# A change to a kernel

A Trainium2 kernel in raw Bass. Each change is traced through the code before it is run; then its result is given, and at the end why.

## The inputs

From the reference program:

~~~python
D_MODEL = 1024
BATCH = 1
SEQ = 2048
DEPTH = 1
GDN_HEAD_DIM = 128
GDN_WIDTH = D_MODEL // 2
GDN_HEADS = GDN_WIDTH // GDN_HEAD_DIM
GDN_CONV = 4
CHUNK = 64
SC_WIDTH = D_MODEL - GDN_WIDTH
SC_GROUPS = 8
SC_CONV = 3
MIX_WIDTH = GDN_WIDTH + SC_WIDTH
IN_COLS = 4 * GDN_WIDTH + 2 * GDN_HEADS + 3 * SC_WIDTH
N_MEM = 256
XATTN_HEADS = 4
XATTN_HEAD_DIM = D_MODEL // XATTN_HEADS
D_FF = ((8 * D_MODEL + 3 * 256 - 1) // (3 * 256)) * 256
EPS = 1e-6
kernel_name = "hybrid_gdn_shortconv_memxattn_block"
_drawn_inputs = setup_inputs
def setup_inputs(seed: int = 0) -> dict:
    key = jax.random.key(seed)
    ks = jax.random.split(key, 24)
    f32 = jnp.float32
    L = DEPTH
    def dense(k, fan_in, shape):
        return jax.random.normal(k, shape, f32) * (fan_in ** -0.5)
    def gain(k, n):
        return 1.0 + 0.02 * jax.random.normal(k, (L, n), f32)
    dt = jnp.exp(jax.random.uniform(ks[5], (L, GDN_HEADS), f32, np.log(1e-3), np.log(1e-1)))
    return {
        "x": jax.random.normal(ks[0], (BATCH, SEQ, D_MODEL), f32),
        "mem": jax.random.normal(ks[1], (BATCH, N_MEM, D_MODEL), f32),
        "norm_mix_g": gain(ks[2], D_MODEL),
        "w_in": dense(ks[3], D_MODEL, (L, D_MODEL, IN_COLS)),
        "conv_qkv_w": dense(ks[4], GDN_CONV, (L, GDN_CONV, 3 * GDN_WIDTH)),
        "a_log": jnp.log(jax.random.uniform(ks[6], (L, GDN_HEADS), f32, 1.0, 16.0)),
        "dt_bias": dt + jnp.log(-jnp.expm1(-dt)),
        "gdn_norm_g": gain(ks[7], GDN_HEAD_DIM),
        "conv_sc_w": dense(ks[8], SC_CONV, (L, SC_CONV, SC_WIDTH)),
        "sc_norm_g": gain(ks[9], SC_WIDTH),
        "w_out": dense(ks[10], MIX_WIDTH, (L, MIX_WIDTH, D_MODEL)),
        "norm_x_g": gain(ks[11], D_MODEL),
        "norm_mem_g": gain(ks[12], D_MODEL),
        "w_xq": dense(ks[13], D_MODEL, (L, D_MODEL, D_MODEL)),
        "w_xk": dense(ks[14], D_MODEL, (L, D_MODEL, D_MODEL)),
        "w_xv": dense(ks[15], D_MODEL, (L, D_MODEL, D_MODEL)),
        "w_xo": dense(ks[16], D_MODEL, (L, D_MODEL, D_MODEL)),
        "norm_ffn_g": gain(ks[17], D_MODEL),
        "w_gate": dense(ks[18], D_MODEL, (L, D_MODEL, D_FF)),
        "w_up": dense(ks[19], D_MODEL, (L, D_MODEL, D_FF)),
        "w_down": dense(ks[20], D_FF, (L, D_FF, D_MODEL)),
        "norm_final_g": 1.0 + 0.02 * jax.random.normal(ks[21], (D_MODEL,), f32),
    }
def setup_inputs(seed=0):
    import zlib
    import numpy as np
    out = dict(_drawn_inputs(seed))
    spreads = {}
    factors = {'gdn_norm_g': 7.845,
     'sc_norm_g': 4.825,
     'norm_x_g': 8.0,
     'norm_mem_g': 8.0,
     'norm_ffn_g': 4.748,
     'norm_final_g': 2.747}
    for name, (base, spread) in spreads.items():
        noise = np.random.default_rng([zlib.crc32(name.encode()), seed]).standard_normal(out[name].shape)
        drawn = base * np.exp(spread * noise) if base else spread * noise
        out[name] = __import__('jax').numpy.asarray(drawn.astype(out[name].dtype))
    for name, factor in factors.items():
        out[name] = (out[name] * factor).astype(out[name].dtype)
    return out
~~~

## The kernel

This version passes the check below. Parts that the changes do not touch are left out, as marked.

~~~python
import concourse.bass as bass
from concourse import mybir
from contextlib import ExitStack
f32 = mybir.dt.float32
f32r = mybir.dt.float32r
ACT = mybir.ActivationFunctionType
ALU = mybir.AluOpType
AX = mybir.AxisListType
P = 128
SEQ = 2048
D = 1024
KT = D // P
HALF = 1024
NHALF = SEQ // HALF
TT = HALF // P
CH = 512
# ... lines 17 to 19 left out
N_MEM = 256
# ... lines 21 to 23 left out
FF = 2816
NPAIR = FF // (2 * P)
EPS = 1e-6
LEVELS = 7
MEM_UNITS = 3 * KT
QKVZ_UNITS = 4 * NH
MIX_UNITS = 3 * 4
# ... lines 31 to 66 stand in the diff
N_VECTOR = sum(on_vector(m) for m in range(DOWN_PARTS))
FFN_UNITS = SPLITS * NF + DOWN_PARTS - N_VECTOR
FFN_LOADS = (NF + 2 * ((DOWN_PARTS + 3) // 4), NF + 2 * ((DOWN_PARTS + 2) // 4))
ATT_UNITS = 8 * HP
# ... lines 71 to 76 left out
PREP = {n: i for i, n in enumerate(
# ... lines 78 to 83 left out
GD = {n: i + 1 for i, n in enumerate(
    "copy sum a neg min bmin w1 wm eq mx rc l1 l2 l3 sp g b1 b2 gc gl fd nb nn".split())}
GATE_DVE = len(GD)
GATE_ACT = 6
CONV_OUT = [1 + g // 4 for g in range(6)]
CONV_OUT_PER = [2, 2, 1, 1]
# ... lines 90 to 96 stand in the diff
X_ACT = dict(p4=0, p6=1, p8=2, p9=3, p10=4, p12=5, p14=6, p15=7)
PRODUCTS = [("g1", "b21"), ("g0", "b11"), ("s1", "t1"), ("s2", "t2"), ("s4", "b22"), ("u1", "t4"),
            ("s3", "t3")]
JOINS = 7
# ... lines 101 to 107 left out
COMBINED = {n: i + 1 for i, n in enumerate(
# ... lines 109 to 120 left out
def block_kernel(nc, x, mem, w_units, w_ab, conv_w, sc_w, a_log, dt_bias, gdn_g, sc_g,
                 g_mix, g_mem, g_x, g_ffn, g_fin, out):
    ctx = ExitStack()
    with ctx:
        cursor = [16512]
        def sb(name, shape, dt=f32, at=None):
            size = 4
            for s in shape[1:]:
                size *= s
            size = (size + 31) // 32 * 32
            if at is None:
                at = cursor[0]
                cursor[0] += size
            else:
                at, at_list = at[0], at
                at_list[0] += size
            assert at + size <= 229344, (name, at + size)
            return nc.alloc_sbuf_tensor_at(name, shape, dt, offset=at)
# ... lines 139 to 149 left out
        gain = sb("gain", [P, D])
# ... lines 151 to 164 left out
        act_hi_at = cursor[0]
        act_hi = sb("act_hi", [P, KT, HALF], f32r)
        act_lo_at = cursor[0]
        act_lo = sb("act_lo", [P, KT, HALF], f32r)
        w_hi_at = cursor[0]
# ... lines 170 to 172 left out
        w_lo_at = cursor[0]
# ... lines 174 to 176 left out
        raw_at = cursor[0]
        raw = [sb(f"raw{i}", [P, D]) for i in range(3)]
        overlay = cursor[0]
        prep_raw = raw[0:2] + [sb(f"prep_raw{i}", [P, D], at=[overlay + 24576 + i * 4096])
# ... lines 181 to 186 left out
        temps = cursor[0]
        h_at = temps - 32768
        xn = sb("xn", [P, 2, D])
        z = [overlay + 32768]
# ... lines 191 to 193 left out
        ab_t = sb("ab_t", [P, HALF], at=[overlay])
        mem_in = sb("mem_in", [P, 2, D], at=[overlay + 8192])
        product = sb("product", [P, 4, D], at=[overlay])
        heads = [[sb(f"heads_{n}{i}", [P, 2, D], f32r, at=[at]) for i, at in enumerate(places)]
                 for n, places in (("hi", (w_hi_at, overlay + 16384)),
                                   ("lo", (w_lo_at, overlay + 24576)))]
        junk = sb("junk", [P, D], at=[overlay + 16384])
        junk_x = [sb("junk_x1", [P, D], at=[raw_at + 8192]), sb("junk_x2", [P, D], at=[raw_at + 4096])]
        mix_even_hi = sb("mix_even_hi", [P, 2, HALF], f32r, at=[act_hi_at])
        mix_even_lo = sb("mix_even_lo", [P, 2, HALF], f32r, at=[act_hi_at + 8192])
# ... lines 204 to 210 stand in the diff
        sc_u = sb("sc_u", [P, 2 + HALF], at=z)
        sc_acc = sb("sc_acc", [P, 2, CH], at=z)
        sc_y = sb("sc_y", [P, 2, CH], at=z)
        qk = sb("qk", [P, 2, 2, NH, P], at=z)
# ... lines 215 to 241 left out
        pp = sb("pp", [P, 2, 2, N_MEM], at=[raw_at + 8192])
# ... lines 243 to 246 left out
        tail = temps + 8192
        extra = overlay + 16384
        def halves(name, shape, hi_at, lo_at):
            return (sb(name + "_hi", shape, f32r, at=[hi_at]), sb(name + "_lo", shape, f32r, at=[lo_at]))
        operand = {n: halves("op_" + n, [P, 4, CH], a, b) for n, a, b in
                   (("t1", act_hi_at, act_hi_at + 8192), ("b22", act_hi_at + 16384, act_hi_at + 24576),
                    ("b21", act_lo_at, act_lo_at + 8192), ("b11", act_lo_at + 16384, act_lo_at + 24576),
                    ("t2", w_hi_at, w_lo_at), ("t4", w_hi_at + 8192, w_lo_at + 8192),
                    ("t3", overlay, overlay + 8192))}
        gu_raw = [raw[0:2], [sb(f"gu_raw{i}", [P, D], at=[temps + i * 4096]) for i in range(2)]]
        sums = {n: sb("sum_" + n, [P, CH], at=[extra + i * 2048])
                for i, n in enumerate(("s1", "s2", "s4", "s3"))}
        part = [halves(f"part{i}", [P, CH], a, a + 2048) for i, a in
                enumerate((extra + 8192, extra + 12288, raw_at + 8192, tail, tail + 4096, tail + 8192,
# ... lines 261 to 292 stand in the diff
        PS = ctx.enter_context(nc.psum_tensor("PS", [P, 8, 512], f32))
        qkvz_d = nc.dram_tensor("qkvz_d", [4, NH, P, SEQ], f32, kind="Internal").ap()
        att_d = nc.dram_tensor("att_d", [2 * ATT_UNITS // 2, P, D], f32, kind="Internal").ap()
        gc_d = nc.dram_tensor("gc_d", [SEQ // P, NH * P], f32, kind="Internal").ap()
        h_d = nc.dram_tensor("h_d", [TT, P, D], f32, kind="Internal").ap()
        a_d = nc.dram_tensor("a_d", [NPAIR * 7, P, CH], f32, kind="Internal").ap()
        t_d = nc.dram_tensor("t_d", [NF, P, D], f32, kind="Internal").ap()
        mix_d = nc.dram_tensor("mix_d", [KT, P, SEQ], f32, kind="Internal").ap()
        S = {}
# ... lines 302 to 325 left out
        sems("prod_full combined copied silu_ready joined a_made s_made a_stored0 a_stored1")
# ... lines 327 to 367 left out
        def down_hi_count(half, m):
            before = sum(on_vector(i) for i in range(m)) + 1
            return half * (NF + N_VECTOR) + NF + before
        def down_lo_count(half, m):
            before = sum(on_vector(i) for i in range(m)) + 1
            return half * HALF_COMBINED + HALF_COMBINED - N_VECTOR + before
        def down_prods(half, s, p=3):
            return half * HALF_PRODS + NF * SPLITS + 4 * s + p + 1
        def added(half, count):
            return half * (NF * JOINS + DOWN_JOINS) + NF * JOINS + count
        def prods(half, j, s, k):
            return half * HALF_PRODS + j * 2 * SPLITS + s * SPLITS + k + 1
# ... lines 380 to 396 left out
        def h_loads(half, i):
            return (half * (H_LOADS + 1) + i) * 16
        def part_source(s, k):
            src = PRODUCTS[k][0]
# ... lines 401 to 431 left out
        def prep_halves(item):
            kind, i = item[0], int(item[1:])
            if kind == "k":
                src = PS[:, i % 2, 0:N_MEM]
# ... lines 436 to 458 left out
        def norm_no(half, which, t):
            return 2 + NORM_ORDER.index((half, which)) * TT + t
# ... lines 461 to 468 left out
        def newton(pool, no, par):
            col = {k: v[:, par:par + 1] for k, v in stat.items()}
# ... lines 471 to 474 left out
            pool.tensor_tensor(col["u"], col["y"], col["y"], ALU.mult).then_inc(own, 1)
            pool.wait_ge(own, no * 4 + 1)
            pool.tensor_tensor(col["w"], col["u"], col["t"], ALU.mult).then_inc(own, 1)
# ... lines 478 to 481 left out
            pool.tensor_tensor(col["r"], col["v"], col["y"], ALU.mult).then_inc(own, 1)
# ... lines 483 to 539 left out
        def part_lo(pool, half, j, s, k):
            hi, lo = part[k]
# ... lines 542 to 544 left out
        def down_lo(pool, half, m):
            hi, lo = down_part[m]
# ... lines 547 to 634 left out
        def squares(act, half, m, par, first=False):
# ... lines 636 to 820 left out
        def prep_hi(act, item):
            act.wait_ge(S["pr_full"], PREP[item] + 1)
            src, hi, lo = prep_halves(item)
            if item[0] == "p":
                i = int(item[1:])
                act.wait_ge(S[f"pr_stored{i % 4}"], i // 4 * 16)
                act.activation(hi[:, 0:CH], src[:, 0:CH], ACT.Copy).then_inc(S["pr_hi"], 1)
            else:
                act.activation(hi, src, ACT.Copy).then_inc(S["pr_hi"], 1)
# ... lines 830 to 903 left out
        def part_hi(act, half, j, s, k, first=False):
# ... lines 905 to 911 left out
            if not first:
                act.wait_ge(S["prod_full"], prods(half, j, s, k) - SPLITS)
# ... lines 914 to 918 left out
                    down_hi(act, half, m)
        def down_hi(act, half, m):
            if m % 4 < 2:
# ... lines 922 to 931 stand in the diff
            def silu(n, i):
                act.wait_ge(S["joined"], of_f(half, j, s, JOINS, n))
                act.activation(copied[s][i][:, :], copied[s][i][:, :], ACT.Silu)\
                    .then_inc(S["silu_ready"], 1)
            for k in range(SPLITS):
                if k == 1:
                    act.wait_ge(S["prod_full"], prods(half, j, s, 1))
# ... lines 939 to 945 left out
        def gates_dve(dve, half, late):
# ... lines 947 to 949 left out
            count = [(0, GD["b2"], GD["fd"])[late]]
            def step(name, op, wait_act=0):
                if count[0]:
                    dve.wait_ge(own, d + count[0])
# ... lines 954 to 956 left out
                count[0] += 1
                assert GD.get(name, count[0]) == count[0], (name, count[0])
            g = {k: v[:, :, :] for k, v in G.items()}
            if late == 1:
# ... lines 961 to 963 left out
                step("fd", lambda: dve.tensor_tensor(g["t1"], g["t0"], g["gc"], ALU.subtract))
                return
            if late == 2:
                step("nb", lambda: dve.tensor_tensor(g["nbeg"], g["beta"], g["egc"], ALU.mult), 6)
                step("nn", lambda: dve.tensor_scalar(g["nbeg"], g["nbeg"], -1.0, None, ALU.mult))
                assert count[0] == GATE_DVE
# ... lines 970 to 975 left out
            step("sum", lambda: dve.tensor_tensor(gate_ab[:, :, :], gate_ab[:, :, :],
                                                  parts[:, :, 0:2 * NH], ALU.add))
# ... lines 978 to 996 left out
        def conv_dve(dve, R, j, u, c, g, ci):
# ... lines 998 to 1007 left out
            for i in (1, 2):
                dve.wait_ge(S["conv_step"], k + i)
                dve.scalar_tensor_tensor(acc, ci[:, c * CH + i:c * CH + i + CH], tap(i), acc,
                                         ALU.mult, ALU.add).then_inc(S["conv_step"], 1)
            dve.wait_ge(S["conv_step"], k + 3)
            dve.scalar_tensor_tensor(acc, ci[:, c * CH + 3:c * CH + 3 + CH], tap(3), acc,
                                     ALU.mult, ALU.add).then_inc(S["conv_ready"], 1)
# ... lines 1015 to 1073 left out
        def sc_tap(dve, R, j, c, i):
            w = scw[:, bass.ds(j, 1), i:i + 1].rearrange("p n k -> p (n k)")
            src = sc_u[:, c * CH + i:c * CH + i + CH]
# ... lines 1077 to 1109 left out
        def chunk_dve(dve, half, m, par, j, first, last):
# ... lines 1111 to 1115 left out
            for step in STEPS:
# ... lines 1117 to 1126 left out
                if step == "a1t":
# ... lines 1128 to 1135 left out
                    dve.tensor_tensor(Xm[:, :, :], over_heads(ident[:, :]), r4(bank(2)),
                                      ALU.subtract).then_inc(S["x_ready"], 1)
# ... lines 1138 to 1147 left out
                if step[0] == "x":
                    dve.wait_ge(S["xy_full"], n * 6 + l)
                    dve.wait_ge(S["x_ready"], n * LEVELS + l)
                    dve.tensor_tensor(
                        odd_blocks(Xm[:, :, :], l), odd_blocks(Xm[:, :, :], l),
                        bank(4)[:, 0:NH * P // 2].rearrange("p (m c) -> p m c", c=1 << l),
                        ALU.subtract).then_inc(S["x_ready"], 1)
# ... lines 1155 to 1200 left out
                if step == "o":
# ... lines 1202 to 1205 left out
                    dve.tensor_scalar(ost["t"][:, :], ost["ss"][:, :], 1.0 / HD, EPS, ALU.mult,
                                      ALU.add).then_inc(S["ost_ready"], 1)
                    dve.wait_ge(S["kv_full"], n + 1)
                    dve.wait_ge(S["s_ready"], n * 4)
                    for hh in range(NH):
                        dve.scalar_tensor_tensor(
                            state[:, hh, :], state[:, hh, :],
                            G["elast"][:, bass.ds(m, 1), hh:hh + 1].rearrange("p n h -> p (n h)"),
                            r4(bank(3))[:, hh, :], ALU.mult, ALU.add).then_inc(S["s_ready"], 1)
# ... lines 1215 to 1222 left out
        def prep_lo(dve, item):
            src, hi, lo = prep_halves(item)
            if item[0] == "p":
# ... lines 1226 to 1228 left out
                dve.tensor_copy(hi[:, CH:D], src[:, CH:D]).then_inc(S["pr_lo"], 1)
            else:
                dve.wait_ge(S["pr_hi"], PREP[item] + 1)
                dve.tensor_tensor(lo, src, hi.bitcast(f32), ALU.subtract).then_inc(S["pr_lo"], 1)
# ... lines 1233 to 1257 left out
        def group_lo(dve, half, g):
            hi, lo = group_halves(g)
# ... lines 1260 to 1262 left out
        def x_sum(dve, half, name):
# ... lines 1264 to 1270 left out
            if kind == "t1":
                done("b11")
                dve.wait_ge(S["xn_ready"], norm_no(half, 2, p + 4) + 1)
                dst, a, b = left[:, 0:CH], right[:, 0:CH], left[:, 0:CH]
            elif kind == "t3":
                made("t1")
                dst, a, b = right[:, 0:CH], right[:, CH:D], right[:, 0:CH]
            elif kind == "t2":
                done("b22")
                made("t3")
                dst, a, b = right[:, CH:D], right[:, CH:D], left[:, 0:CH]
            else:
                done("b21")
                made("t2")
                dst, a, b = left[:, CH:D], left[:, CH:D], right[:, CH:D]
            dve.tensor_tensor(dst, a, b, ALU.subtract).then_inc(S["combined"], 1)
        def weight_sums(dve, half, j, s, first=False):
# ... lines 1288 to 1304 left out
        def joins(dve, half, j, s):
            buf = copied[s]
            def join(n, dst, a, k, earlier=0):
                dve.wait_ge(S["prod_full"], prods(half, j, s, k))
                if earlier:
                    dve.wait_ge(S["joined"], of_f(half, j, s, JOINS, earlier))
                dve.tensor_tensor(buf[dst][:, :], buf[a][:, :], bank(k), ALU.add)\
                    .then_inc(S["joined"], 1)
# ... lines 1313 to 1322 left out
        def gate_up_dve(dve, half, j, s, following):
# ... lines 1324 to 1326 left out
            for i in range(2):
                c = 2 * (1 - i)
                dve.wait_ge(S["silu_ready"], of_f(half, j, s, 2, 2 - i))
                dve.wait_ge(S["joined"], of_f(half, j, s, JOINS, (5, 7)[i]))
# ... lines 1331 to 1335 left out
        def row_sums(dve, half, j, s):
            one, two = copied
            def total(k, dst, a, b, op):
                if k > 1:
                    dve.wait_ge(S["s_made"], s_count(half, j, k - 1))
                dve.tensor_tensor(dst[:, :], a[:, :], b[:, :], op).then_inc(S["s_made"], 1)
            dve.wait_ge(S["a_made"], of_f(half, j, s, 2, 2))
            if s == 0:
                total(1, one[3], one[0], one[2], ALU.subtract)
            else:
                total(2, two[3], one[2], two[2], ALU.add)
                dve.wait_ge(S["a_stored0"], rows_stored(half, j + 1, 0))
                total(3, one[3], two[2], one[3], ALU.subtract)
                total(4, two[1], two[0], one[3], ALU.subtract)
        def column_sums(dve, j):
# ... lines 1351 to 1354 left out
                     (second[:, 1, :], second[:, 1, :], first[:, 0, :]),
                     (second[:, 0, :], second[:, 1, :], second[:, 0, :])]
            for i, (dst, a, b) in enumerate(steps):
                if i > 0:
# ... lines 1359 to 1379 stand in the diff
            dve.tensor_tensor(dst, dst, src, ALU.add).then_inc(S["joined"], 1)
        def vector_lo(dve, half, m):
            hi, lo = down_part[m]
            dve.wait_ge(S["copied"], down_hi_count(half, m))
            dve.tensor_tensor(flat(lo[:, :, :]), flat(down_raw[m % 4][:, :, :]),
                              flat(hi[:, :, :]).bitcast(f32), ALU.subtract)\
# ... lines 1386 to 1390 left out
        def sums_norm(pe, n, hi=sq_hi, b=6):
            pe.wait_ge(S["sql_ready"], n + 1)
            for i in range(2):
                nc.tensor.matmul(bank(b + i), ones_r[:, :], hflat(hi[:, i, :, :]),
# ... lines 1395 to 1578 left out
        def _(sp):
# ... lines 1580 to 1589 left out
            def load_gain(g, before):
                sp.wait_ge(S["xn_ready"], before)
                sp.dma_start(gain[:, :], g[0:1, :].broadcast_to([P, D])).then_inc(S["gain_in"], 16)
            sp.dma_start(mem_in[:, :, :], mem.rearrange("(t p) c -> p t c", p=P))\
                .then_inc(S["gain_in"], 16)
            sp.dma_start(gain[:, :], g_mem[0:1, :].broadcast_to([P, D])).then_inc(S["gain_in"], 16)
            def load_small():
                for dst, src in ((cw[:, :, :, :], conv_w), (scw[:, :, :], sc_w), (scg[:, :, :], sc_g),
# ... lines 1598 to 1600 left out
                    sp.dma_start(dst, src).then_inc(S["const_in"], 16)
                sp.wait_ge(S["const_made"], 9)
                sp.dma_start(raw[2][:, 0:KT * 8], w_ab).then_inc(S["const_in"], 16)
            def load_x(half, k):
                    sp.wait_ge(S["xn_ready"], half * (norm_no(0, 3, 2 * k + 1) + 1))
                    sp.dma_start(h[:, 2 * k:2 * k + 2, :], x[half * TT + 2 * k:half * TT + 2 * k + 2, :, :]
                                 .rearrange("n p c -> p n c")).then_inc(S[f"h_in{k}"], 16)
# ... lines 1608 to 1625 left out
            for half in range(NHALF):
# ... lines 1627 to 1633 left out
                def load_residual(k):
                    sp.dma_start(h[:, 2 * k:2 * k + 2, :],
                                 x[half * TT + 2 * k:half * TT + 2 * k + 2, :, :]
                                 .rearrange("n p c -> p n c")).then_inc(S[f"h_in{k}"], 16)
# ... lines 1638 to 1650 left out
                for i in range(ATT_UNITS):
                    if i == 10:
                        load_gain(g_ffn, norm_no(half, 2, 0))
                    load_att(half, i)
                def load_units(dst, sem, first):
                    for i in range(2):
                        sp.dma_start(dst[i][:, :], w_units[bass.ds(first + i, 1), :, :]
# ... lines 1658 to 1673 left out
                def store_rows(j, s, names):
                    for name, src in names:
                        sp.dma_start(a_d[bass.ds(j * 7 + ROWS.index(name), 1), :, :]
                                     .rearrange("n p c -> p (n c)"), src[:, :])\
                            .then_inc(S[f"a_stored{s}"], 16)
                def store_a(j, s):
                    made = of_f(half, j, s, 2, 2)
                    sums_done = s_count(half, j, 4 if s else 1)
                    one, two = copied
                    sp.wait_ge(S["a_made"], made)
                    store_rows(j, s, [("A12", two[0]), ("A22", two[2])] if s else [("A11", one[0])])
                    sp.wait_ge(S["s_made"], sums_done)
# ... lines 1686 to 1692 stand in the diff
                        source = t_d[2 * j + k, :, c * CH:(c + 1) * CH]
                    else:
                        c = int(col[2]) - 1
                        source = w_units[SRC_FFN + j * 6 + 4 + k, :, c * CH:(c + 1) * CH]
                    ready = S[f"raw_ready{m % 4}"] if m % 4 < 2 else S[PREP_RAW[m % 4]]
                    sp.dma_start(down_raw[m % 4][:, 0, :], source).then_inc(ready, 16)
                    sp.dma_start(down_raw[m % 4][:, 1, :], a_d[j * 7 + ROWS.index(row), :, :])\
                        .then_inc(ready, 16)
                def load_next_x(t):
                    sp.wait_ge(S[f"h_in{t % 4}"], x_loads(t) - 16)
                    sp.dma_start(x_in[:, t % 2, :], x[TT * (half + 1) + t, :, :])\
                        .then_inc(S[f"h_in{t % 4}"], 16)
                def load_h(k):
                    sp.dma_start(h[:, 2 * k:2 * k + 2, :],
                                 h_d[2 * k:2 * k + 2, :, :].rearrange("n p c -> p n c"))\
                        .then_inc(S[f"h_in{k}"], 16)
# ... lines 1709 to 1712 left out
                for t in range(TT):
                    if t == 4:
                        sp.wait_ge(S["ss_ready"], norm_no(half, 2, 3) + 1)
# ... lines 1716 to 1718 left out
                    if t % 2 == 1:
                        sp.wait_ge(S[f"h_in{t // 2}"], h_loads(half, 3))
                    sp.dma_start(h_d[t, :, :], h[:, t, :]).then_inc(S[f"h_in{t // 2}"], 16)
                if half == 0:
                    sp.wait_ge(S["prod_full"], prods(half, 0, 0, 4))
                    for k in range(2):
                        sp.wait_ge(S[f"h_in{k}"], h_loads(half, 4))
                with sp.Fori(0, NPAIR - 1) as j:
# ... lines 1727 to 1734 left out
                last = NPAIR - 1
# ... lines 1736 to 1740 left out
                sp.wait_ge(S["pr_stored1"], 64 + 32 * (NPAIR if half else last))
# ... lines 1742 to 1754 left out
                if half == 0:
                    store_t(last)
                    sp.wait_ge(S["pr_stored1"], 64 + 32 * NPAIR)
                sp.wait_ge(S["prod_full"], prods(half, last, 1, SPLITS - 1))
                for k in range(2):
                    load_h(k)
                sp.wait_ge(S["a_stored0"], rows_stored(half, NPAIR, 0))
                sp.wait_ge(S["a_stored1"], rows_stored(half, NPAIR, 1))
                for k in range(2, 4):
                    load_h(k)
                for m in range(10, DOWN_PARTS):
                    down_ready(sp, half, m - 4)
                    load_part(m)
                    if half + 1 < NHALF:
                        if m == 10:
                            load_gain(g_mix, norm_no(half + 1, 0, 0))
                            sp.wait_ge(S["prod_full"], prods(half, last, 1, SPLITS - 1))
# ... lines 1772 to 1783 left out
        def _(pool):
# ... lines 1785 to 1806 left out
            for lo in (0, 64):
                pool.wait_ge(made(), n)
                pool.memset(group_ones[lo:lo + 64, lo:lo + 64], 1.0).then_inc(made(), 1)
# ... lines 1810 to 1856 left out
            def att_lo(half, i):
                hi, lo = att_halves(i)
# ... lines 1859 to 1867 left out
            for half in range(NHALF):
# ... lines 1869 to 1878 left out
                for i in range(KT // 2):
                    for k in range(2):
                        hi = mix_rows(i)[0][:, k, :]
                        lo = mix_rows(i)[1][:, k, :]
# ... lines 1883 to 1917 left out
        def _(act):
# ... lines 1919 to 1939 left out
            def norm_hi(t, count, b=None):
                b = 4 + 2 * (t % 2) if b is None else b
                act.wait_ge(S[f"tr_full{t % 2}"], count + 1)
# ... lines 1943 to 1945 left out
            def norm_act(half, which, ready):
                def hi(t):
                    norm_hi(t, transposed(half, which) + t // 2)
                for s in range(TT + 2):
# ... lines 1950 to 1957 left out
                    if s >= 2 and which == 3:
                        t = s - 2
                        act.wait_ge(S["xn_ready"], norm_no(half, 3, t) + 1)
# ... lines 1961 to 1989 left out
            def x_stats(i):
                act.wait_ge(S[f"h_in{X_ORDER[i] // 2}"], h_loads(0, 1))
# ... lines 1992 to 2025 left out
            for half in range(NHALF):
# ... lines 2027 to 2104 left out
                def stats(t):
# ... lines 2106 to 2109 left out
                    if t < 4:
                        norm_stats(h[:, t, :], junk_x[1][:, :], t % 2, norm_no(half, 2, t))
                    else:
                        norm_stats(h[:, t, :].rearrange("p (a b) -> p a b", b=P),
                                   junk_t1[:, :, CH - P:CH], t % 2, norm_no(half, 2, t))
# ... lines 2115 to 2118 left out
                with act.Fori(0, NPAIR - 2) as j:
                    gate_up_act(act, half, j + 1, 0, lambda k: part_hi(act, half, j + 1, 1, k))
                    gate_up_act(act, half, j + 1, 1, lambda k: part_hi(act, half, j + 2, 0, k))
                gate_up_act(act, half, NPAIR - 1, 0, lambda k: part_hi(act, half, NPAIR - 1, 1, k))
                gate_up_act(act, half, NPAIR - 1, 1,
                            lambda k: first_down_hi(act, half, k))
                act.preload_act_table_set("natural_log_exp_and_others")
                for m in range(6, DOWN_PARTS):
                    down_hi(act, half, m)
                    s = step_of(m)
                    if half + 1 == NHALF or m != parts_of(s)[-1]:
                        continue
                    if s in X_STEPS:
                        t = X_STEPS[s]
                        act.wait_ge(S[f"h_in{t % 4}"], x_loads(t))
# ... lines 2134 to 2148 stand in the diff
                dve.wait_ge(S["nstat"], no * 4 + 4)
                dve.scalar_tensor_tensor(dst, src, stat["r"][:, par:par + 1], gain[:, :],
                                         ALU.mult, ALU.mult).then_inc(S["xn_ready"], 1)
            def norm_lo(t, hi_count, b=None):
                b = 4 + 2 * (t % 2) if b is None else b
                dve.wait_ge(S["tr_hi"], hi_count + 1)
                dve.tensor_tensor(act_lo[:, :, t * P:(t + 1) * P],
                                  bank(b, 2).rearrange("p b (k t) -> p (b k) t", k=4),
                                  act_hi[:, :, t * P:(t + 1) * P].bitcast(f32), ALU.subtract)\
                    .then_inc(S[f"tr_lo{t % 2}"], 1)
            def row_add(t, rp, b=0):
                dve.wait_ge(S[f"row_full{t % 2}"], rp * 4 + t // 2 + 1)
                dve.wait_ge(S[f"row_out{t % 2}"], rp * 4)
                dve.tensor_tensor(h[:, t, :], h[:, t, :], flat(bank(b + 2 * (t % 2), 2)), ALU.add)\
                    .then_inc(S[f"row_out{t % 2}"], 1)
            def norm_dve(half, which, rp):
                for s in range(TT + 3):
# ... lines 2166 to 2171 left out
                    if 1 <= s <= TT:
# ... lines 2173 to 2175 left out
                        norm_tile(h[:, t, :], h[:, t, :] if which == 3 else xn[:, t % 2, :],
                                  gain_mix if which == 0 else gain, t % 2,
                                  norm_no(half, which, t))
            dve.wait_ge(S["gain_in"], 2 * 16)
            for t in range(2):
                norm_tile(mem_in[:, t, :], xn[:, t, :], gain, t, t)
            for t in range(2):
                norm_lo(t, t)
            def x_tile(i):
                row = h[:, X_ORDER[i], :]
                norm_tile(row, row, gain_mix, i % 2, norm_no(0, 0, i))
            def x_lo(i):
                t = X_ORDER[i]
                dve.wait_ge(S["tr_hi"], i + 3)
                dve.tensor_tensor(act_lo[:, :, t * P:(t + 1) * P],
                                  bank(2 * (i % 2), 2).rearrange("p b (k t) -> p (b k) t", k=4),
                                  act_hi[:, :, t * P:(t + 1) * P].bitcast(f32), ALU.subtract)\
# ... lines 2193 to 2202 left out
            for half in range(NHALF):
# ... lines 2204 to 2224 left out
                def first_add(t):
                    if t % 2 == 0:
                        dve.wait_ge(S[f"h_in{t // 2}"], h_loads(half, 2))
# ... lines 2228 to 2246 left out
                def x_norm_tile(t):
                    dve.wait_ge(S[f"h_in{t // 2}"], h_loads(half, 3 + t % 2))
# ... lines 2249 to 2292 left out
                groups(*range(18, 28))
                gate_up_dve(dve, half, 0, 0, lambda: weight_sums(dve, half, 0, 1))
                with dve.Fori(0, NPAIR - 1) as j:
                    gate_up_dve(dve, half, j, 1, lambda: weight_sums(dve, half, j + 1, 0))
# ... lines 2297 to 2309 stand in the diff
                    if half + 1 < NHALF and s + 1 in X_STEPS:
                        x = X_STEPS[s + 1]
                        if x == 0:
                            dve.wait_ge(S["gain_in"], gains(half + 1, 0))
                        norm_tile(x_in[:, x % 2, :], x_in[:, x % 2, :], gain, x % 2,
                                  norm_no(half + 1, 0, x))
                    if half + 1 < NHALF and s - 1 in X_STEPS:
                        x = X_STEPS[s - 1]
                        norm_lo(x, group_tr_hi(half + 1, x - 1 - 2 * TT), 6)
                    if s + 2 < DOWN_STEPS:
# ... lines 2320 to 2326 stand in the diff
            def three(out_ap, whi, wlo, xhi, xlo, start, stop):
                nc.tensor.matmul(out_ap, whi, xhi, start=start, stop=False)
                nc.tensor.matmul(out_ap, whi, xlo, start=False, stop=False)
# ... lines 2330 to 2335 left out
            def transpose_tile(t, count, xn_count, b=None, src=xn):
                b = 4 + 2 * (t % 2) if b is None else b
                pe.wait_ge(S["xn_ready"], xn_count + 1)
                pe.wait_ge(S[f"tr_lo{t % 2}"], count)
                for k in range(KT):
                    last = nc.tensor.transpose(PS[:, b + k // 4,
                                                  (k % 4) * P:(k % 4 + 1) * P],
                                               src[:, t % 2, k * P:(k + 1) * P], ident[:, :])
                last.then_inc(S[f"tr_full{t % 2}"], 1)
            def row_pass(half, rp, n_u, slots, a_hi, a_lo, ready, norm=None, between=None,
                         second=None):
                pe.wait_ge(S["w_lo_ready"], n_u + 2)
                for s in range(TT + 2):
# ... lines 2349 to 2369 left out
                    if norm is not None and 2 <= s < TT + 1:
                        transpose_tile(s - 2, transposed(half, norm) + (s - 2) // 2,
                                       norm_no(half, norm, s - 2))
# ... lines 2373 to 2375 left out
            def transpose_group(half, g):
                kind, p = GROUPS[g]
                if kind[0] == "b":
                    pe.wait_ge(S["xn_ready"], norm_no(half, 2, p + OPERAND_TILE[kind][0]) + 1)
# ... lines 2380 to 2398 left out
            def product(half, j, s, k):
# ... lines 2400 to 2405 left out
                last.then_inc(S["prod_full"], 1)
            def gate_up_pe(half, j, s):
                for k in range(SPLITS):
                    if k == 1:
                        pe.wait_ge(S["copied"], of_f(half, j, s, 1, 0))
                    else:
                        free = {0: 1, 2: 3, 3: 3, 4: 4, 5: 7, 6: 7}[k]
                        pe.wait_ge(S["joined"], of_f(half, j, s, JOINS, free - JOINS))
# ... lines 2414 to 2438 left out
            def down_step(half, s):
                for m in parts_of(s):
                    down_ready(pe, half, m)
                for p in range(4):
                    u = 4 * s + p
# ... lines 2444 to 2450 stand in the diff
                        last = three(bank(u % 6), hi[:, 1, ps], lo[:, 1, ps], hi[:, 0, :], lo[:, 0, :],
                                     m == parts_of(s)[0], m == parts_of(s)[-1])
                    last.then_inc(S["prod_full"], 1)
                if half + 1 < NHALF and s in X_STEPS:
                    x = X_STEPS[s]
# ... lines 2456 to 2458 left out
                    transpose_tile(x, transposed(half + 1, 0) + x // 2,
                                   norm_no(half + 1, 0, x), 6, x_in)
# ... lines 2461 to 2523 left out
            def x_transposes(i):
                pe.wait_ge(S["xn_ready"], norm_no(0, 0, i) + 1)
# ... lines 2526 to 2541 left out
            for half in range(NHALF):
# ... lines 2543 to 2558 left out
                pe.wait_ge(S["joined"], half * (NF * JOINS + DOWN_JOINS))
# ... lines 2560 to 2634 left out
                for i in range(KT // 2):
                    hi = [mix_rows(i)[0][:, k, :] for k in (0, 1)]
                    lo = [mix_rows(i)[1][:, k, :] for k in (0, 1)]
# ... lines 2638 to 2724 left out
~~~

## The check

Each version is built for the chip and then run in the instruction-level simulator with its race detector on. The run must end, and the outputs must be finite and agree with the reference within bounds. A version can fail by a data race, a semaphore race, a deadlock, NaN or inf, wrong values, a read of memory that it has not written, or a refusal by the build. The simulator fills memory that was never written with NaN and refuses most reads of bytes that still belong to an earlier tile.

## Change 1, to the kernel above

~~~diff
--- before.py
+++ after.py
@@ -31,36 +31,40 @@
 OUT_UNITS = KT
 NF = FF // P
 SPLITS = 7
-DOWN_OPS = [("A11", "B11"), ("S2", "T2"), ("S3", "T3"), ("S1", "T1"), ("A12", "B21"), ("S4", "B22"),
+DOWN_OPS = [("S2", "T2"), ("A11", "B11"), ("A12", "B21"), ("S4", "B22"), ("S1", "T1"), ("S3", "T3"),
             ("A22", "T4")]
-DOWN_SUM = ["z1", "z6", "z7", "z5", "h11", "h12", "h21"]
-FOLDS = {35: ["z1 h11"], 36: ["z1 z6"], 37: ["z6 z7", "z6 h12"], 38: ["z7 h21"],
-         39: ["z7 h22", "z5 h12"], 40: ["z5 h22"]}
-DOWN_STEPS = 7 * (1 + NPAIR // 2)
+DOWN_SUMS = [("z6",), ("z6", "h11"), ("h11",), ("h12",), ("h12", "h22"), ("h21", "h22"), ("h21",)]
+FOLDS = {30: ["z6 h12"], 31: ["z6 h21"], 32: ["z6 h22"]}
+DOWN_STEPS = 7 * (NPAIR // 2)
 DOWN_PARTS = 7 * NPAIR
+TRIPLE = DOWN_STEPS - 7
+FIRST_TRIPLE = 2 * TRIPLE
 ROWS = [x[0] for x in DOWN_OPS]
 def step_of(m):
-    return m if m < 7 else 7 + (m - 7) // 2
+    return m // 2 if m < FIRST_TRIPLE else TRIPLE + (m - FIRST_TRIPLE) // 3
 def parts_of(s):
-    return [s] if s < 7 else [2 * s - 7, 2 * s - 6]
+    if s < TRIPLE:
+        return [2 * s, 2 * s + 1]
+    return [FIRST_TRIPLE + 3 * (s - TRIPLE) + e for e in range(3)]
 def pair_of(m):
     q = step_of(m) // 7
-    return 2 * q - 1 + (m - 7) % 2 if q else 0
+    return 2 * q + (m % 2 if m < FIRST_TRIPLE else (m - FIRST_TRIPLE) % 3)
 def on_vector(m):
-    return m % 3 == 2 and 11 <= m < 63
+    return m % 6 == 2 and 14 <= m < FIRST_TRIPLE
 def sum_counts():
     count, last, add, fold = 0, {}, {}, {}
     for s in range(DOWN_STEPS):
         for p in range(4):
-            count += 1
-            dst = (DOWN_SUM[s % 7], p)
-            add[s, p] = (count, last.get(dst, 0))
-            last[dst] = count
+            add[s, p] = []
+            for name in DOWN_SUMS[s % 7]:
+                count += 1
+                add[s, p].append((count, last.get((name, p), 0)))
+                last[name, p] = count
         for name in FOLDS.get(s, ()):
             for p in range(4):
                 count += 1
                 src, dst = [(x, p) for x in name.split()]
-                fold[name, p] = (count, max(last[src], last.get(dst, 0)))
+                fold[name, p] = (count, max(last[src], last[dst]))
                 last[dst] = count
     return count, add, fold
 DOWN_JOINS, ADDED, FOLDED = sum_counts()
@@ -90,7 +94,7 @@
 ROW_PASSES = KT // 2 + HP
 H_LOADS = 5
 NORM_ORDER = [(0, 0), (0, 1), (0, 2), (1, 0), (0, 3), (1, 1), (1, 2), (1, 3)]
-X_STEPS = {12 + 3 * i: i for i in range(TT)}
+X_STEPS = {8 + 3 * i: i for i in range(TT)}
 X_ORDER = [0, 1, 2, 3, 6, 7, 4, 5]
 X_TILE = dict(k7=[0, 1, 2], p1=[3], t5=[4], p3=[5], t7=[6], p5=[7])
 X_STATS = dict(p0=[3], t5=[4], p2=[5], t7=[6], p4=[7])
@@ -204,7 +208,7 @@
         mix_one_hi = sb("mix_one_hi", [P, 2, HALF], f32r, at=[act_hi_at + 16384])
         mix_one_lo = sb("mix_one_lo", [P, 2, HALF], f32r, at=[act_hi_at + 24576])
         mix_third = sb("mix_third", [P, D], at=[act_lo_at])
-        junk_last = sb("junk_last", [P, D], at=[temps])
+        junk_last = sb("junk_last", [P, D], at=[overlay + 16384])
         mix_first = sb("mix_first", [P, 2, D], at=[229344 - 8192])
         gain_mix = sb("gain_mix", [P, D], at=[overlay + 20480])
         z = [overlay]
@@ -261,32 +265,26 @@
                            h_at))]
         copied = [[sb(f"copied{s}_{i}", [P, CH], at=[h_at + (4 + 2 * s) * 4096 + i * 2048])
                    for i in range(4)] for s in range(2)]
-        def slot_at(m):
-            if m < 4:
-                return act_lo_at + m * 8192
-            if m < 6:
-                return act_hi_at + (m - 4) * 8192
-            return (w_hi_at, w_lo_at, w_hi_at + 8192, w_lo_at + 8192, overlay)[(m - 6) % 5]
-        down_part = {}
-        for m in range(11):
-            down_part[m] = [sb(f"down_{n}{m}", [P, 2, CH], f32r, at=[slot_at(m) + o])
-                            for n, o in (("hi", 0), ("lo", 4096))]
-        for m in range(11, DOWN_PARTS):
-            down_part[m] = down_part[m - 5]
+        down_part = []
+        for m, (hi_at, lo_at) in enumerate(
+                [(act_lo_at + i * 8192, act_lo_at + i * 8192 + 4096) for i in range(4)] +
+                [(act_hi_at + i * 8192, act_hi_at + i * 8192 + 4096) for i in range(2)] +
+                [(at, at + 4096) for at in (w_hi_at, w_lo_at, overlay + 24576, w_hi_at + 8192,
+                                            w_lo_at + 8192, overlay, overlay + 8192)] +
+                [(tail + 8192, raw_at + 8192)]):
+            down_part.append([sb(f"down_{n}{m}", [P, 2, CH], f32r, at=[at])
+                              for n, at in (("hi", hi_at), ("lo", lo_at))])
+        for m in range(14, DOWN_PARTS):
+            down_part.append(down_part[m - 8])
         down_raw = [sb(f"down_raw{i}", [P, 2, CH], at=[at]) for i, at in
                     enumerate((raw_at, raw_at + 4096, temps, temps + 4096))]
-        z1 = sb("z1", [P, 4, CH], at=[overlay + 24576])
         z6 = sb("z6", [P, 4, CH], at=[tail])
-        z7 = sb("z7", [P, 4, CH], at=[overlay + 8192])
-        z5 = [sb("z5_0", [P, 2, CH], at=[tail + 8192]), sb("z5_1", [P, 2, CH], at=[raw_at + 8192])]
         t_rows = [sb(f"t_rows{i}", [P, 2, CH], at=[h_at + 4096 + i * 4096]) for i in range(2)]
         def partial(name, p):
             if name[0] == "h":
                 c = int(name[2]) - 1
                 return h[:, p + 4 * (int(name[1]) - 1), c * CH:(c + 1) * CH]
-            if name == "z5":
-                return z5[p // 2][:, p % 2, :]
-            return {"z1": z1, "z6": z6, "z7": z7}[name][:, p, :]
+            return z6[:, p, :]
         x_in = sb("x_in", [P, 2, D], at=[extra])
         junk_x0 = sb("junk_x0", [P, KT, HALF], at=[act_hi_at])
         junk_t1 = sb("junk_t1", [P, 8, CH], at=[act_hi_at])
@@ -922,10 +920,11 @@
                 act.wait_ge(S[f"raw_ready{m % 4}"], down_loaded(half, m))
             else:
                 act.wait_ge(S[PREP_RAW[m % 4]], down_loaded(half, m))
-            if m < 11:
-                act.wait_ge(S["prod_full"], prods(half, NPAIR - 1, 1, (0, 1, 2, 3, 5, 6)[m // 2]))
+            if m < 14:
+                k = (0, 0, 1, 1, 2, 2, 3, 3, 3, 5, 5, 6, 6, 5)[m]
+                act.wait_ge(S["prod_full"], prods(half, NPAIR - 1, 1, k))
             else:
-                act.wait_ge(S["prod_full"], down_prods(half, step_of(m - 5)))
+                act.wait_ge(S["prod_full"], down_prods(half, step_of(m - 8)))
             act.activation(flat(down_part[m][0][:, :, :]), flat(down_raw[m % 4][:, :, :]), ACT.Copy)\
                 .then_inc(S["copied" if on_vector(m) else "w_hi_ready"], 1)
         def gate_up_act(act, half, j, s, following):
@@ -1359,21 +1358,20 @@
                     dve.wait_ge(S["pr_lo"], FIRST_PREP + 4 * j + i)
                 dve.tensor_tensor(dst, a, b, ALU.subtract).then_inc(S["pr_lo"], 1)
         def down_add(dve, half, s, p):
-            count, before = ADDED[s, p]
-            name = DOWN_SUM[s % 7]
-            dst = partial(name, p)
             b = bank((4 * s + p) % 6)
             dve.wait_ge(S["prod_full"], down_prods(half, s, p))
-            if name[0] == "h" and s < 7:
-                t = p + 4 * (int(name[1]) - 1)
-                dve.wait_ge(S[f"h_in{t // 2}"], h_loads(half, 5))
-            if before:
-                dve.wait_ge(S["joined"], added(half, before))
-            if name[0] == "z" and s < 7:
-                dve.tensor_copy(dst, b).then_inc(S["joined"], 1)
-            else:
-                dve.tensor_tensor(dst, dst, b, ALU.subtract if name == "h21" else ALU.add)\
-                    .then_inc(S["joined"], 1)
+            for name, (count, before) in zip(DOWN_SUMS[s % 7], ADDED[s, p]):
+                dst = partial(name, p)
+                if name[0] == "h" and s < 7:
+                    t = p + 4 * (int(name[1]) - 1)
+                    dve.wait_ge(S[f"h_in{t // 2}"], h_loads(half, 5))
+                if before:
+                    dve.wait_ge(S["joined"], added(half, before))
+                if s == 0:
+                    dve.tensor_copy(dst, b).then_inc(S["joined"], 1)
+                else:
+                    dve.tensor_tensor(dst, dst, b, ALU.subtract if s % 7 == 6 else ALU.add)\
+                        .then_inc(S["joined"], 1)
         def down_fold(dve, half, name, p):
             src, dst = [partial(x, p) for x in name.split()]
             dve.wait_ge(S["joined"], added(half, FOLDED[name, p][1]))
@@ -1686,7 +1684,7 @@
                     store_rows(j, s, [("S1", two[3]), ("S2", one[3]), ("S4", two[1])] if s
                                else [("S3", one[3])])
                 def load_part(m):
-                    j, (row, col) = pair_of(m), DOWN_OPS[m % 7 if m < 7 else step_of(m) % 7]
+                    j, (row, col) = pair_of(m), DOWN_OPS[step_of(m) % 7]
                     k, c = int(col[1]) - 1, 0
                     if col[0] == "T":
                         k, c = {"T1": (0, 0), "T3": (0, 1), "T4": (1, 0), "T2": (1, 1)}[col]
@@ -2134,15 +2132,15 @@
                         norm_stats(x_in[:, t % 2, :].rearrange("p (a b) -> p a b", b=P),
                                    junk_x0[:, :, t * P:(t + 1) * P], t % 2,
                                    norm_no(half + 1, 0, t))
-                    if s - 2 in X_STEPS:
-                        t = X_STEPS[s - 2]
+                    if s - 4 in X_STEPS:
+                        t = X_STEPS[s - 4]
                         norm_hi(t, transposed(half + 1, 0) + t // 2, 6)
                 if half + 1 < NHALF:
-                    act.wait_ge(S["prod_full"], down_prods(half, DOWN_STEPS - 1))
+                    act.wait_ge(S["prod_full"], down_prods(half, step_of(71)))
                     for u in range(2):
                         split_hi(nth_load(half + 1, L_QKVZ, u), u, u)
                 norm_act(half, 3, lambda t: act.wait_ge(
-                    S["joined"], added(half, ADDED[40 + t // 4, t % 4][0])))
+                    S["joined"], added(half, ADDED[32 + t // 4 * 2, t % 4][0][0])))
         @block.vector
         def _(dve):
             def norm_tile(src, dst, gain, par, no):
@@ -2297,13 +2295,13 @@
                     gate_up_dve(dve, half, j + 1, 0, lambda: weight_sums(dve, half, j + 1, 1))
                 gate_up_dve(dve, half, NPAIR - 1, 1, None)
                 for s in range(DOWN_STEPS):
-                    if s == DOWN_STEPS - 1:
+                    if s == DOWN_STEPS - 2:
                         dve.wait_ge(S["gain_in"], gains(half, 3))
                     for p in range(4):
                         down_add(dve, half, s, p)
-                        if s == DOWN_STEPS - 1 and p >= 2:
-                            norm_tile(h[:, p - 2, :], h[:, p - 2, :], gain, p % 2,
-                                      norm_no(half, 3, p - 2))
+                        if s >= DOWN_STEPS - 2 and p % 2 == 1:
+                            t = 2 * (s - DOWN_STEPS + 2) + p // 2
+                            norm_tile(h[:, t, :], h[:, t, :], gain, t % 2, norm_no(half, 3, t))
                     for name in FOLDS.get(s, ()):
                         for p in range(4):
                             down_fold(dve, half, name, p)
@@ -2320,7 +2318,7 @@
                         for m in parts_of(s + 2):
                             if on_vector(m):
                                 vector_lo(dve, half, m)
-                for t in range(2, TT):
+                for t in range(4, TT):
                     norm_tile(h[:, t, :], h[:, t, :], gain, t % 2, norm_no(half, 3, t))
         @block.tensor
         def _(pe):
@@ -2444,7 +2442,7 @@
                     if u < 6:
                         pe.wait_ge(S["joined"], added(half, (3, 3, 3, 3, 4, 7)[u] - JOINS))
                     else:
-                        pe.wait_ge(S["joined"], added(half, ADDED[(u - 6) // 4, (u - 6) % 4][0]))
+                        pe.wait_ge(S["joined"], added(half, ADDED[(u - 6) // 4, (u - 6) % 4][-1][0]))
                     ps = slice(p * P, (p + 1) * P)
                     for m in parts_of(s):
                         hi, lo = down_part[m]
~~~

### Trace

1. Hunks, in order.
 - Tables: `DOWN_OPS` reordered, `DOWN_SUMS` allows two targets per product, `FOLDS` moved, steps are 35, parts come in twos then threes, `on_vector` changed, `sum_counts` adapted.
 - `X_STEPS` becomes 8, 11, ..., 29.
 - `junk_last` moves from `temps` to `overlay + 16384`.
 - `down_part` gets 14 slots, reused at distance 8; `z1`, `z7`, `z5` go.
 - `down_hi`: slot-free waits for `m < 14`, then `step_of(m - 8)`.
 - `down_add`: one product bank feeds one or two sums.
 - `load_part`: operands taken by `step_of(m) % 7`.
 - Scalar: `norm_hi` at `s - 4`, split wait at `step_of(71)`, final statistics at joins of steps 32 and 34.
 - Vector: final `norm_tile` calls interleaved into steps 33 and 34.
 - Tensor: bank release waits on the last join of a bank.

2. Tables. `NPAIR` = 11, so `DOWN_STEPS` = 35, `TRIPLE` = 28, `FIRST_TRIPLE` = 56. Steps 0..27 take parts 0..55; steps 28..34 take 56..76, which is 77 parts. `pair_of` gives pairs 0,1 / 2,3 / 4,5 / 6,7 / 8,9,10: each product sees every pair once. Vector parts are 14, 20, 26, 32, 38, 44, 50, so `N_VECTOR` = 7, all in the two-part zone.

3. Is the algebra still right? z6 = S2T2 + A11B11. h11 = A11B11 + A12B21. h12 = S4B22 + S1T1 + z6. h22 = S1T1 + S3T3 + z6. h21 = S3T3 − A22T4 + z6. The old folds gave the same: z1 into h11 and z6, z6 into z7 and h12, z7 into h21 and h22, z5 into h12 and h22. `s % 7 == 6` subtracts A22T4 only, which targets h21 alone. z6 is final at step 29 and the folds are at 30, 31, 32. The values agree.

4. Is each sum initialised? `if s == 0: dve.tensor_copy` writes z6 before step 1 adds. The h targets are first touched at s = 1 (h11), 3 (h12), 4 (h22), 5 (h21), all `s < 7`, each behind `h_in` at `h_loads(half, 5)`. SP issues `load_h` behind gate/up products and `a_stored`, not behind down products, so the earlier first use at step 1 cannot close a cycle. `fold` uses `last[dst]`, present since h12, h21, h22 were all added before step 30.

5. Join counts. Per round 10 joins per row group: 5 × 40 + 12 = 212 = `DOWN_JOINS`. Vector issues adds then folds in `sum_counts` order. A bank is read twice in steps with two names; PE now waits `ADDED[...][-1][0]`, the second reader. Both reads come from one engine, so no PSUM conflict.

6. First use of slots against the FFN operands. Parts 0,1 cover b21 (product k = 0), 2,3 b11 (k = 1), 4,5 t1 (k = 2), 6,7 t2 (k = 3), 9,10 t4 (k = 5), 11,12 t3 (k = 6). Part 8 at `overlay + 24576` covers `part[0]` and `part[1]`, read by k = 0, 1; wait k = 3. Part 13 covers `part[5]` (`tail + 8192`) and `part[2]` (`raw_at + 8192`); wait k = 5. The wait tuple matches. z6 at `tail`, 8192 bytes, covers `part[3]` and `part[4]` and ends where slot 13 begins. `extra..extra+8192` stays with `x_in`; no slot reaches it.

7. Reuse: part m takes slot m − 8 and ACT waits for `step_of(m - 8)`. For m = 73 that is part 65, step 31; for 76 it is part 68, step 32. Pool and Vector write lo only after hi is signalled, so they inherit the wait.

8. Does `norm_lo` on Vector against `norm_hi` on ACT deadlock? Vector at step s0 + 1 needs ACT past the hi parts of step s0 + 4.
 - Two-part zone, s0 = 8: ACT's part 25 needs part 17, step 8, done. SP's load of 25 needs part 21, step 10, ready; vector part 20 was finished by `vector_lo` at Vector step 8, earlier than step 9.
 - s0 = 26: ACT must pass part 64, which waits for part 56, step 28. Vector stands after the adds of step 27. PE step 28 needs joins up to step 27 p = 1: met.
 - s0 = 29: ACT must pass part 73, waiting for step 31. Vector stands after adds and folds of step 30. PE step 31, u = 127, needs `ADDED[30, 1]`: met. Parts 65..67 need steps 28, 28 and 29's parts: 65 − 8 = 57, 66 − 8 = 58, 67 − 8 = 59, all done.
 No cycle here.

9. `norm_tile` for next x at Vector step s0 − 1 needs ACT statistics after the parts of s0; those need products of s0 − 4 in the two-part zone. For s0 = 29 the last part 61 needs part 53, step 26; Vector is at 28. Met.

10. Final norm. ACT statistics for t < 4 wait `ADDED[32, t][0][0]`: h12, the last change to rows 0..3. For t ≥ 4 they wait step 34, h21, after h22 at 33 and its fold at 32. Vector normalises row 0 at step 33 p = 1; steps 33 and 34 change rows 4..7 only, so in-place writes are safe.
 Cycle? In half 0 ACT first waits `down_prods(half, 33)`. PE's u = 135 needs `ADDED[32, 1]`, done before Vector's step 33. Then statistics 0 and 1 need no later join; 2 and 3 wait for Vector's `norm_tile` of rows 0 and 1, behind joins of step 33, and those calls need only statistics 0 and 1. Statistics 4 needs join (34, 0), which Vector issues before its wait for row 2. No cycle.

11. The split at `step_of(71)` = 33: units 0 and 1 go to the start of w_hi and w_lo, last held by parts 70 (step 32) and 71 (step 33). Covered if a unit is 4096 bytes; w_hi's shape is left out. Their raw source needs `down_raw` 0 and 1 free: last parts 76 and 73, whose hi waits are steps 32 and 31.

12. `junk_last` overlaps `x_in[:, 0]`, last read by the transpose of x = 6 after PE step 26. ACT writes after joins of step 32, which follow PE products issued later; the Trainium skill states that PE's matmuls complete in program order. Ordered. In the next half `qk` reaches this range; its writers' waits are left out, though they follow ACT's later work.

13. `gain` for half 3's norm: the wait moved from the last step to step 33. SP's `load_gain` for it and the raw loads after the parts are left out. If SP waited there for step 34 before the gain load, Vector could not reach it, as PE's u = 139 needs `ADDED[33, 1]`. The printed lines do not show such a wait. `load_next_x` placement is also left out.

14. `load_part` now needs pairs 0 and 1 for parts 0..9, where formerly pairs up to 2 were needed; `pr_stored1` at `64 + 32 * last` covers their T rows.

15. Forecast: no fault follows from the printed lines. The riskiest new access is Vector's in-place `norm_tile` of row 0 in step 33, closed by the statistics' wait on `ADDED[32, ...]` and by PE needing only step 32 joins for step 33. What remains is the unseen SP order of step 13, a possible hang. A pass is expected.

Verdict before the run: it passes the check (chance of passing: 75 in 100).

### Result

The version passed the check. It also gave the right result on a Trainium2 chip.

## Why change 1 passed

A near version failed with a data race:

~~~text
RaceCondition: Single-core race (core 0)
WRITE(junk_last_132) without proper synchronization with prior op READ(down_raw2_246) which is Pool instruction #1145, but this WRITE is only synchronized with Pool instructions through #1143.
Prior Instruction I-3196 :  PL TensorTensor wait:S[w_hi_ready]>=574 out=[dt.float32r@down_lo10_237_set:[[1024, 128], [1, 1024]]] in=[dt.float32@down_raw2_246_set:[[1024, 128], [1, 1024]], dt.float32@down_hi10_236_set:[[1024, 128], [1, 1024]]] op=AluOpType.subtract  update:S[w_lo_ready]++1
[cut]
~~~

From that version to this one:

~~~diff
--- before.py
+++ after.py
@@ -209,5 +209,5 @@
         mix_one_lo = sb("mix_one_lo", [P, 2, HALF], f32r, at=[act_hi_at + 24576])
         mix_third = sb("mix_third", [P, D], at=[act_lo_at])
-        junk_last = sb("junk_last", [P, D], at=[temps])
+        junk_last = sb("junk_last", [P, D], at=[overlay + 16384])
         mix_first = sb("mix_first", [P, 2, D], at=[229344 - 8192])
         gain_mix = sb("gain_mix", [P, D], at=[overlay + 20480])
~~~

Step 32 joins are an early gate for the final norm's squares. `norm_act(half, 3, ...)` now waits `ADDED[32 + t // 4 * 2, ...]`, which for rows 0 to 3 is step 32 of 35, while parts 74, 75 and 76 belong to step 34. Part 74 is loaded into `down_raw[2]`, which sits at `temps`, the old address of `junk_last`.

The near version shows the clash. Slot 10 recurs every eight parts. Part 66 belongs to step 31, whose products need its low half, so the unordered read is that of part 74. The Pool subtract reads `down_raw2` and writes `down_lo10`, and the `junk_last` write is ordered only through Pool #1143, not #1145. That fits ACT learning of part 72 through `down_ready(sp, half, m - 4)` ahead of the load of part 76.

The starting kernel kept `temps` safe. Its statistics waited `ADDED[40 + t // 4, ...]`, and there part 74 belonged to step 40, whose products need its low half.

`at=[overlay + 16384]` removes the overlap: no down slot or raw buffer reaches those 4096 bytes. In half 0 their last user in the printed lines, `x_in[:, 0]`, is read for x = 6 after PE step 26, before the step 32 products that ACT waits for. Half 1 loads no next x; there the last users are the sums `s1` and `s2`, whose halves feed gate/up products, which come before all down products. The rule is in the code and the message: a write to bytes that another engine's earlier instruction reads needs an ordering wait.

The trace in hindsight. The forecast was right. Step 12 decided it: it orders the `junk_last` write after the transpose of x = 6 through step 32, which covers half 0 only, since half 1 has no next x. It never asked why `temps` had become unsafe, so the hazard that the near run shows went unnamed, and the last step ranked the in-place `norm_tile` riskiest instead.

Step 13 is false in "half 3's norm": `NHALF` is 2, and `gains(half, 3)` concerns norm 3 of each half. Its doubt about a gain load stuck behind step 34 is settled by the run, which ended. Steps 11, 13 and 14 and the remark on `qk` in step 12 rested on left-out lines. The counts 35 steps, 77 parts, 7 Vector parts and 212 joins recount correctly.

To carry over. When a wait is moved to an earlier step, recheck each scratch buffer written behind it: list what else lies at its address and whether the new, earlier wait still covers the last reader on every engine.
